# A change to a kernel

A Trainium2 kernel in raw Bass. Each change is traced through the code before it is run; then its result is given, and at the end why.

## The inputs

From the reference program:

~~~python
D_MODEL = 1024
BATCH = 1
SEQ = 512
DEPTH = 2
GRID_W = 64
CTX_LEN = 256
N_MIXERS = 3
RMS_EPS = 1e-6
CONV_WIDTH = 3
HGRN_HEADS = 8
HGRN_HEAD_DIM = D_MODEL // HGRN_HEADS
HGRN_CHUNK = 32
S5_GROUP = 16
S5_GROUPS = D_MODEL // S5_GROUP
S5_STATE = 64
S5_MIN_STEP = 1e-3
S5_MAX_STEP = 1e-1
S5_CLIP = 1e-4
PEER_HEADS = 8
PEER_NKEYS = 128
PEER_EXPERTS = PEER_NKEYS * PEER_NKEYS
PEER_QDIM = 256
PEER_HALF = PEER_QDIM // 2
PEER_TOPK = 16
PEER_BLOCK = 128
PEER_V_SCALE = 0.5
kernel_name = 'hybrid_conv_hgrn2_s5_peer_dit'
_drawn_inputs = setup_inputs
def setup_inputs(seed: int = 0) -> dict:
    key = jax.random.key(seed)
    ks = iter(jax.random.split(key, 40))
    nrm = lambda shape, scale: scale * jax.random.normal(next(ks), shape, jnp.float32)
    n_a, n_b, n_c = (_n_layers_of(kk) for kk in range(N_MIXERS))
    D = D_MODEL
    inv = D ** -0.5
    G, P, GC = S5_GROUPS, S5_STATE, S5_GROUP
    lam_im0 = math.pi * jnp.arange(P, dtype=jnp.float32)
    return {
        'x': nrm((BATCH, SEQ, D), 1.0),
        'c': nrm((BATCH, D), 1.0),
        'ctx': nrm((BATCH, CTX_LEN, D), 1.0),
        'c_ctx': nrm((D,), 1.0),
        'ada_w': nrm((DEPTH, D, 6 * D), 0.5 * inv),
        'ada_b': nrm((DEPTH, 6 * D), 0.02),
        'norm1_g': 1.0 + nrm((DEPTH, D), 0.02),
        'norm2_g': 1.0 + nrm((DEPTH, D), 0.02),
        'conv_w_in': nrm((n_a, D, 3 * D), inv),
        'conv_k': nrm((n_a, CONV_WIDTH, D), CONV_WIDTH ** -0.5),
        'conv_w_out': nrm((n_a, D, D), inv),
        'hgrn_w_in': nrm((n_b, D, 5 * D), inv),
        'hgrn_lb': nrm((DEPTH, 2, D), 0.1),
        'hgrn_norm_g': 1.0 + nrm((n_b, D), 0.02),
        'hgrn_w_out': nrm((n_b, D, D), inv),
        's5_lambda_re': -0.5 + nrm((n_c, 2, G, P), 0.01),
        's5_lambda_im': lam_im0 + nrm((n_c, 2, G, P), 0.01),
        's5_log_step': jax.random.uniform(next(ks), (n_c, 2, G), jnp.float32, math.log(S5_MIN_STEP), math.log(S5_MAX_STEP)),
        's5_b_re': nrm((n_c, G, P, GC), (2 * GC) ** -0.5),
        's5_b_im': nrm((n_c, G, P, GC), (2 * GC) ** -0.5),
        's5_c_re': nrm((n_c, 2, G, GC, P), (2 * P) ** -0.5),
        's5_c_im': nrm((n_c, 2, G, GC, P), (2 * P) ** -0.5),
        's5_d': nrm((n_c, D), 1.0),
        's5_w_glu': nrm((n_c, D, 2 * D), inv),
        'peer_w_q': nrm((DEPTH, D, PEER_HEADS * PEER_QDIM), inv),
        'peer_keys': nrm((DEPTH, PEER_HEADS, 2, PEER_NKEYS, PEER_HALF), PEER_HALF ** -0.5),
        'peer_u': nrm((DEPTH, PEER_EXPERTS, D), inv),
        'peer_v': nrm((DEPTH, PEER_EXPERTS, D), PEER_V_SCALE),
        'final_g': 1.0 + nrm((D,), 0.02),
    }
def setup_inputs(seed=0):
    import zlib
    import numpy as np
    out = dict(_drawn_inputs(seed))
    spreads = {}
    factors = {'ctx': 8.0,
     'c_ctx': 8.0,
     'norm1_g': 2.881,
     'norm2_g': 26.456,
     'hgrn_lb': 8.0,
     'hgrn_norm_g': 42.514,
     'final_g': 2.717}
    for name, (base, spread) in spreads.items():
        noise = np.random.default_rng([zlib.crc32(name.encode()), seed]).standard_normal(out[name].shape)
        drawn = base * np.exp(spread * noise) if base else spread * noise
        out[name] = __import__('jax').numpy.asarray(drawn.astype(out[name].dtype))
    for name, factor in factors.items():
        out[name] = (out[name] * factor).astype(out[name].dtype)
    return out
~~~

## The kernel

This version passes the check below. Parts that the changes do not touch are left out, as marked.

~~~python
from contextlib import ExitStack
import concourse.bass as bass
from concourse import mybir
from concourse.alu_op_type import AluOpType as ALU
ACT = mybir.ActivationFunctionType
AX = mybir.AxisListType
F32 = mybir.dt.float32
F32R = mybir.dt.float32r
BF16 = mybir.dt.bfloat16
U32 = mybir.dt.uint32
P = 128
D = 1024
KC = D // P
SEQ, CTX = 512, 256
TOK = SEQ + CTX
GRID_W = 64
HEADS = 8
TOPK = 16
NKEYS = 128
LISTS = 2 * HEADS
CHUNK = 32
XCH = SEQ // CHUNK
CCH = CTX // CHUNK
NCH = XCH + CCH
EPS = 1e-6
LOWEST = -3.0e38
RAW = 4
SPLIT = 2
STAGE_T = 32
QUAD = 4
# ... lines 31 to 37 stand in the diff
class Trunk:
    def __init__(self, nc, ctx, a):
        self.nc, self.a = nc, a
        def sb(name, shape, dt=F32):
            return ctx.enter_context(nc.sbuf_tensor(name, shape, dt))
        def sem(name):
            return ctx.enter_context(nc.semaphore(name))
        self.own = []
        self.own_ctx = ExitStack()
        self.xT = sb("xT", [P, KC, TOK])
        self.h_hi = sb("h_hi", [P, KC, SEQ], F32R)
        self.h_lo = sb("h_lo", [P, KC, SEQ], F32R)
        self.hc_hi = self.hc_lo = None
        self.raw = sb("w_raw", [P, RAW, D])
        self.w_hi = sb("w_hi", [P, SPLIT, D], F32R)
        self.w_lo = sb("w_lo", [P, SPLIT, D], F32R)
        self.ident = sb("ident", [P, P])
        self.ones = sb("ones", [P, P])
        self.iota = sb("iota", [P, P])
        self.eps = sb("eps", [P, 1])
        self.mod = sb("mod", [P, 2, 2, 48])
        self.gs = sb("gs", [P, 2, 2, 2, KC])
        self.gains = sb("gains", [P, 6, KC])
        self.lb = sb("lb", [P, 2, 2, KC])
        self.psum = ctx.enter_context(nc.psum_tensor("psum", [P, 8, 512], F32))
        self.raw_in = [sem(f"raw_in{i}") for i in range(RAW)]
        self.raw_at = [0] * RAW
        self.rows_in = [sem(f"rows_in{i}") for i in range(max(UBUF, *VBUF))]
        self.rows_at = [0] * len(self.rows_in)
        self.hi_done = sem("w_hi_done")
        self.lo_done = sem("w_lo_done")
        self.tile_done = sem("tile_product_done")
        self.acc_free = [sem(f"acc_free{x}") for x in range(2)]
# ... lines 71 to 76 stand in the diff
    def retire(self):
        with self.nc.Block() as block:
            @block.gpsimd
            def _(pool):
                for s in self.own:
                    pool.sem_clear(s)
        self.own = []
# ... lines 84 to 113 stand in the diff
                pe.matmul(out, wh, lo[:, k], start=False, stop=False)
                last = pe.matmul(out, wl, hi[:, k], start=False, stop=(k == KC - 1))
        if ks[-1] == KC - 1:
            last.then_inc(self.tile_done, 1)
    def wait_product(self, eng, i):
        eng.wait_ge(self.tile_done, i + (self.tiles + SPLIT + 1))
    def acc(self, s, tokens):
        return self.psum[:, self.wide * s:self.wide * s + self.wide, :].rearrange("p b n -> p (b n)")[:, 0:tokens]
    def count_rows(self, n, slots):
        for x in range(slots):
            self.rows_at[x] += 16 * len(range(x, n, slots))
    def end_stage(self, n, n_raw):
        self.tiles += n
        for s in range(n_raw):
            self.raw_at[s] += 16 * n // n_raw
def norm_scales(t, dve, layer, done):
# ... lines 130 to 134 left out
def stage_setup(t):
    nc, a = t.nc, t.a
    with ExitStack() as ctx:
        sb = lambda n, s, d=F32: ctx.enter_context(nc.sbuf_tensor(n, s, d))
# ... lines 139 to 145 left out
        row = sb("mod_row", [2, 6 * D])
# ... lines 147 to 152 left out
        N = 6 * D // 512
        with nc.Block() as block:
# ... lines 155 to 180 left out
            def _(act):
# ... lines 182 to 185 left out
                with act.Fori(0, N // 2) as q:
                    for s in range(2):
                        act.wait_ge(row_mm, q * 2 + (3 + s + 1))
                        act.activation(row[:, bass.ds(q * 1024 + s * 512, 512)], t.psum[0:2, s, :],
                                       ACT.Copy).then_inc(row_out, 1)
            @block.tensor
            def _(pe):
                pe.sem_inc(row_mm, 3)
                pe.sem_inc(row_out, 2)
                pe.sem_inc(t.lo_done, RAW)
                pe.sem_inc(t.tile_done, SPLIT)
# ... lines 197 to 213 left out
            def _(dve):
# ... lines 215 to 217 left out
                dve.tensor_tensor(lbr[:], lbr[:], lbm[:].unsqueeze(1).to_broadcast([P, 2, 2, KC]),
                                  ALU.subtract).then_inc(lb_step, 1)
# ... lines 220 to 229 left out
                dve.tensor_tensor(t.lb[:, 0], lbs[:], lbr[:, 0], ALU.subtract).then_inc(lb_step, 1)
# ... lines 231 to 239 left out
def stage_norm(t, layer, n, tokens):
# ... lines 241 to 245 left out
    with ExitStack() as ctx:
        sb = lambda nm, s, d=F32: ctx.enter_context(nc.sbuf_tensor(nm + tag, s, d))
# ... lines 248 to 254 left out
        xn_done, hi_done, lo_done = (t.sem(s + tag) for s in ("xn_", "hi_", "lo_"))
# ... lines 256 to 258 left out
        with nc.Block() as block:
            @block.scalar
            def _(act):
# ... lines 262 to 266 left out
                act.activation(rs[:], t.acc(0, tokens), ACT.Sqrt, bias=t.eps[:],
                               scale=1.0 / D).then_inc(root, 1)
                if final:
                    return
                for k in range(KC):
                    act.wait_ge(xn_done, len(segs) * (k + 1))
                    for t0, w, c in segs:
                        act.activation(h_hi[c][:, k], xn[:, k % 3, t0:t0 + w], ACT.Identity,
                                       bias=shift(k, c)).then_inc(hi_done, 1)
# ... lines 276 to 284 left out
            def _(dve):
# ... lines 286 to 299 left out
                def scaled(k):
                    if k >= 3:
                        dve.wait_ge(lo_done, len(segs) * (k - 2))
# ... lines 303 to 308 left out
                for k in range(KC):
                    if k + 2 < KC:
                        scaled(k + 2)
                    dve.wait_ge(hi_done, len(segs) * (k + 1))
                    for t0, w, c in segs:
                        dve.scalar_tensor_tensor(out=h_lo[c][:, k], in0=xn[:, k % 3, t0:t0 + w],
                                                 scalar=shift(k, c), in1=h_hi[c][:, k].bitcast(F32),
                                                 op0=ALU.add, op1=ALU.subtract).then_inc(lo_done, 1)
                dve.wait_ge(lo_done, len(segs) * KC)
# ... lines 318 to 326 left out
def stage_conv(t, y_hi, y_lo):
# ... lines 328 to 332 left out
    ADA = 48 * BODY // n
    with ExitStack() as ctx:
        sb = lambda nm, s, d=F32: ctx.enter_context(nc.sbuf_tensor(nm, s, d))
# ... lines 336 to 340 left out
        cond = sb("cond_rows", [P, 2, D])
        aw = sb("ada_rows", [P, ADA_SLOTS, D])
        product = sb("ada_product", [P, D])
        dots = sb("ada_dots", [P, 2, ADA])
        bias = sb("ada_bias1", [P, 2, 48])
        cond_in, cond_done, ada_done, mod_done = (t.sem("ada1_" + x) for x in ("cond_in", "cond", "dots", "mod"))
# ... lines 347 to 351 left out
        with nc.Block() as block:
            @block.sync
            def _(sp):
# ... lines 355 to 357 left out
                with sp.Fori(0, n // BODY) as q:
                    for i in range(BODY):
                        t.load(sp, t.a["conv_w_in"][bass.ds(q * BODY + i, 1)].rearrange("a p n -> p (a n)"),
                               q * BODY + i, i % RAW, RAW, None)
# ... lines 362 to 366 left out
            def _(pool):
                with pool.Fori(0, n // BODY) as q:
                    for i in range(BODY):
                        t.lo(pool, q * BODY + i, i % RAW, i % SPLIT)
            @block.tensor
            def _(pe):
                with pe.Fori(0, n // BODY) as q:
                    for i in range(BODY):
                        t.product(pe, q * BODY + i, i % SPLIT, t.moving(T))
            @block.scalar
            def _(act):
                def evac(q, i):
                    m = i // 3
                    c = q * (BODY // 3) + m
                    if i % 3 == 0:
                        t.wait_product(act, q * BODY + i)
                        act.wait_ge(z_done, c + 1)
                        act.activation(gc[:], t.acc(i % SPLIT, T), ACT.Copy).then_inc(gc_done, 1)
                        act.wait_ge(gc_done, c + 1)
                        act.sem_inc(t.acc_free[i % SPLIT], 1)
                    if i % 3 == 2:
                        act.wait_ge(y_done, c + 1)
                        act.activation(y_hi[:, bass.ds(c, 1), :].rearrange("p a n -> p (a n)"), y[:],
                                       ACT.Copy).then_inc(yhi_done, 1)
                act.wait_ge(cond_in, 16)
                act.activation(cond[:], cond[:], ACT.Silu).then_inc(cond_done, 1)
                with act.Fori(0, n // BODY) as q:
                    for i in range(BODY):
                        t.hi(act, q * BODY + i, i % RAW, i % SPLIT, q * (BODY // RAW) + i // RAW)
# ... lines 396 to 399 left out
            def _(dve):
# ... lines 401 to 405 left out
                def ada(q, j):
# ... lines 407 to 410 left out
                    for c in range(2):
                        dve.tensor_tensor_reduce(row if c else product[:], row, cond[:, c], 1.0, 0.0, ALU.mult,
                                                 ALU.add, dots[:, c, j:j + 1]).then_inc(ada_done, 1)
                with dve.Fori(0, n // BODY) as q:
                    for m in range(BODY // 3):
# ... lines 416 to 446 left out
                        dve.tensor_tensor(y_lo[:, bass.ds(c, 1), :].rearrange("p a n -> p (a n)"), y[:],
                                          y_hi[:, bass.ds(c, 1), :].rearrange("p a n -> p (a n)").bitcast(F32),
                                          ALU.subtract).then_inc(ylo_done, 1)
# ... lines 450 to 452 left out
                    dve.tensor_tensor(t.mod[:, 1, :, bass.ds(q * ADA, ADA)], dots[:],
# ... lines 454 to 459 left out
        t.end_stage(n, RAW)
def stage_mix_out(t, layer, w_name, tokens, moving):
    nc = t.nc
    segs = [(0, SEQ, 0)] + ([(SEQ, CTX, 1)] if tokens == TOK else [])
    with ExitStack() as ctx:
        tmp = ctx.enter_context(nc.sbuf_tensor(f"mix{layer}", [P, 2, tokens], F32))
        copied, added = t.sem(f"mix_copied{layer}"), t.sem(f"mix_added{layer}")
        with nc.Block() as block:
            @block.sync
            def _(sp):
                for i in range(KC):
                    t.load(sp, t.a[w_name][i], i, i % RAW, RAW, None)
            @block.gpsimd
            def _(pool):
                for i in range(KC):
                    t.lo(pool, i, i % RAW, i % SPLIT)
            @block.tensor
            def _(pe):
                for i in range(KC):
                    t.product(pe, i, i % SPLIT, moving)
            @block.scalar
            def _(act):
                def evac(i):
# ... lines 483 to 485 left out
                    act.activation(tmp[:, i % 2], t.acc(i % SPLIT, tokens),
                                   ACT.Copy).then_inc(copied, 1)
                    act.wait_ge(copied, i + 1)
                    act.sem_inc(t.acc_free[i % SPLIT], 1)
                for i in range(KC):
                    t.hi(act, i, i % RAW, i % SPLIT, i // RAW)
# ... lines 492 to 504 left out
        t.end_stage(KC, RAW)
def stage_rank(t, layer, tokens, top, top_i, h_tok):
# ... lines 507 to 510 left out
    with ExitStack() as ctx:
        sb = lambda nm, s, d=F32: ctx.enter_context(nc.sbuf_tensor(nm + tag, s, d))
        keys = sb("keys", [P, LISTS, NKEYS])
        qT = sb("qT", [P, 2, tokens])
        sc = sb("sc", [P, 2, blocks, NKEYS])
# ... lines 516 to 524 left out
        with nc.Block() as block:
            @block.sync
            def _(sp):
                sp.dma_start(keys[:], t.a["peer_keys"][layer]).then_inc(k_in, 16)
                with sp.Fori(0, n // BODY) as q:
                    for i in range(BODY):
                        t.load(sp, t.a[f"peer_w_q{layer}"][bass.ds(q * BODY + i, 1)].rearrange(
                            "a p n -> p (a n)"), q * BODY + i, i % RAW, RAW, None)
            @block.gpsimd
            def _(pool):
                with pool.Fori(0, n // BODY) as q:
                    for i in range(BODY):
                        t.lo(pool, q * BODY + i, i % RAW, i % SPLIT)
            @block.tensor
            def _(pe):
# ... lines 540 to 557 left out
                t.product(pe, 0, 0, t.moving(tokens))
                turn_h(pe)
                with pe.Fori(0, n // BODY - 1) as q:
                    for i in range(BODY):
                        t.product(pe, q * BODY + (i + 1), (i + 1) % SPLIT, t.moving(tokens))
                        scores(q * BODY + i, i)
                for i in range(n - BODY, n):
                    if i + 1 < n:
                        t.product(pe, i + 1, (i + 1) % SPLIT, t.moving(tokens))
                    scores(i, i)
            @block.scalar
            def _(act):
                act.sem_inc(s_done, 1)
                act.sem_inc(taken, 2)
                def query(c, i):
                    t.wait_product(act, c)
                    act.wait_ge(s_mm, c + 1)
                    act.activation(qT[:, i % 2], t.acc(i % SPLIT, tokens),
                                   ACT.Copy).then_inc(q_done, 1)
                    act.wait_ge(q_done, c + 1)
                    act.sem_inc(t.acc_free[i % SPLIT], 1)
                def score(c, i):
                    act.wait_ge(s_mm, c + 3)
                    act.wait_ge(taken, c + 1)
                    for h in range(0, blocks, 4):
                        m = min(4, blocks - h)
                        last = act.activation(sc[:, i % 2, h:h + m], t.psum[:, 4 + h // 4, 0:m * P].rearrange(
                            "p (b k) -> p b k", k=P), ACT.Copy)
# ... lines 586 to 589 left out
                for i in range(SPLIT):
                    t.hi(act, i, i % RAW, i % SPLIT, 0)
                for s in range(S):
                    act.wait_ge(h_turned, s + 1)
                    act.activation(h_tok[:, s], t.psum[:, 6:8, :].rearrange("p b n -> p (b n)"),
                                   ACT.Copy).then_inc(h_tok_done, 1)
                with act.Fori(0, n // BODY - 1) as q:
                    for i in range(BODY):
                        c = q * BODY + i
                        query(c, i)
                        t.hi(act, c + SPLIT, (i + SPLIT) % RAW, i % SPLIT, q + (i + SPLIT) // RAW)
                        score(c, i)
                for i in range(n - BODY, n):
                    query(i, i)
                    if i + SPLIT < n:
                        t.hi(act, i + SPLIT, (i + SPLIT) % RAW, i % SPLIT, (i + SPLIT) // RAW)
                    score(i, i)
            @block.vector
            def _(dve):
                for s in range(S):
                    t0 = tokens - (S - s) * P
                    hi, lo = (t.hc_hi, t.hc_lo) if t0 >= SEQ else (t.h_hi, t.h_lo)
                    at = slice(t0 % SEQ, t0 % SEQ + P)
                    dve.tensor_tensor(h_sum[:, s], hi[:, :, at].bitcast(F32), lo[:, :, at].bitcast(F32),
# ... lines 614 to 641 left out
                        dve.tensor_copy(dst(top_i), i8[:, s].rearrange("p b a k -> p b (a k)")).then_inc(taken_v, 1)
                        dve.wait_ge(taken_v, c * 2 + 2)
                        dve.sem_inc(taken, 1)
        t.end_stage(n, RAW)
def stage_gates(t, layer, tokens, top, top_i, h_tok, idx, weight, g_dram, act_dram):
    nc = t.nc
    S = SPARSE[layer]
    blocks = tokens // P
    dense = blocks - S
    Td = dense * P
    lead = LEAD[layer]
    per = (NKEYS - lead) // dense
    GB = P // 4
    gap = per * KC // GB
    assert lead + dense * per == NKEYS and per * KC == gap * GB
# ... lines 657 to 663 stand in the diff
    with ExitStack() as ctx:
        sb = lambda nm, s, d=F32: ctx.enter_context(nc.sbuf_tensor(nm + tag, s, d))
        cand = sb("cand", [P, HEADS, K, K])
        pick = cand
        best = sb("best", [P, HEADS, K])
        pos = sb("pos", [P, HEADS, K], U32)
        half_u = sb("half_u", [P, 2, HEADS * K], U32)
        half = sb("half", [P, 2, HEADS * K])
        topf = sb("topf", [P, LISTS, K])
        sel = sb("sel", [P, 4, HEADS * K])
        ex = sb("ex", [P, HEADS, K])
        den = sb("den", [P, HEADS])
        gate_T = sb("gate_T", [P, 2, 2, P])
        eq_i = sb("eq_i", [P, EQ, 4, P], F32R)
        eq_j = sb("eq_j", [P, EQ, 4, P], BF16)
        oj = sb("oj", [P, OJ, 2, 4, P], F32R)
        stage = sb("stage", [P, 2, NKEYS, STAGE_T])
# ... lines 681 to 686 stand in the diff
        dv, ex_in, ex_done, h_ready = (t.sem(x + tag) for x in ("dv", "ex_in", "ex_done", "h_ready"))
        sel_ready, sel_T, oh_ready, oj_ready = (t.sem(x + tag) for x in ("sel_ready", "sel_T", "oh_ready", "oj_ready"))
        g_mm, g_cp = (t.sem(x + tag) for x in ("g_mm", "g_cp"))
        stored = [t.sem(f"stored{x}{tag}") for x in range(2)]
        idx_done, u_used, pre_gelu = (t.sem(x + tag) for x in ("idx_done", "u_used", "pre_gelu"))
        u_in, u_at = t.rows_in, list(t.rows_at)
        END = NKEYS * KC
        def start(b):
            return (lead + b * per) * KC
        def at(g):
            return start(g // GB) + g % GB * gap + gap // 2
        group_at = {at(g): g for g in range(dense * GB)}
        turn_at = {start(b) - 12: b for b in range(dense)}
        order = [(lead * KC // 2, True, 0), (lead * KC - 14, False, 0)]
        for b in range(1, max(dense, S)):
            order += [(start(b - 1) + per * KC // 3 * 2 // (2 if b < dense else 1), True, b)] if b < S else []
            order += [(start(b) - 16, False, b)] if b < dense else []
        def dots_by(p):
            p0 = lead * KC // 2 + 16
            return max(0, min(dots, dots * (p - p0) // (END - 16 - p0)))
        turn_h = [next(p for p in range(END) if dots_by(p) >= P * s) for s in range(1, S)]
        def on_pool(c):
            return c < lead or c % 2
        with nc.Block() as block:
            @block.vector
            def _(dve):
                bc = lambda ap, shape: ap.to_broadcast(shape)
                steps, here, dotted, turned = [0], [0], [0], [0]
                def step(ins):
                    steps[0] += 1
                    ins.then_inc(dv, 1)
                    dve.wait_ge(dv, steps[0])
# ... lines 719 to 725 stand in the diff
                        s, r = d // P, d % P
                        if r == 0:
                            dve.wait_ge(h_ready, s + 1)
                        dve.wait_ge(u_in[d % UBUF], u_at[d % UBUF] + 16 * (d // UBUF + 1))
                        row = ubuf[:, d % UBUF].rearrange("p (b n) -> p b n", b=2)
                        dve.scalar_tensor_tensor(out=row, in0=row, scalar=1.0, in1=h_row, op0=ALU.mult,
                                                 op1=ALU.mult,
                                                 accum_out=pre_act[:, s, r:r + 1]).then_inc(u_used, 1)
                        dotted[0] += 1
                def sel_in(b):
                    dve.wait_ge(sel_T, b + 1)
                    if b >= 2:
                        dve.wait_ge(oj_ready, (b - 1) * GB)
                    step(dve.tensor_copy(gate_T[:, b % 2].rearrange("p c x -> p (c x)"),
                                         t.psum[:, 6 + b % 2, 2 * P:4 * P]))
                def one_hots(g):
                    b, r = g // GB, g % GB * 4
                    if g % GB == 0:
                        sel_in(b)
                    if g >= EQ:
                        dve.wait_ge(g_mm, g - EQ + 1)
                        dve.wait_ge(oj_ready, g - EQ + 1)
                    for c, eq in ((0, eq_i), (1, eq_j)):
                        x = t.psum[:, 6 + b % 2, c * P + r:c * P + r + 4]
                        last = dve.tensor_tensor(eq[:, g % EQ], bc(t.iota[:].unsqueeze(1), [P, 4, P]),
                                                 bc(x.unsqueeze(2), [P, 4, P]), ALU.is_equal)
                    last.then_inc(oh_ready, 1)
                def advance(upto):
# ... lines 754 to 760 stand in the diff
                            dots_to(dots_by(p))
                        here[0] += 1
                def select(b, sparse, between):
                    tb = top[:, b].rearrange("p (h c) k -> p h c k", c=2)
                    step(dve.tensor_tensor(cand[:], bc(tb[:, :, 0, :].unsqueeze(3), [P, HEADS, K, K]),
                                           bc(tb[:, :, 1, :].unsqueeze(2), [P, HEADS, K, K]), ALU.add))
                    between()
                    flat = lambda h: cand[:, h].rearrange("p a b -> p (a b)")
                    for part in range(2):
                        o = 8 * part
                        t.settle(dve)
                        for h in range(HEADS):
                            last = dve.max(best[:, h, o:o + 8], flat(h))
                        step(last)
                        between()
# ... lines 776 to 788 left out
                    step(dve.tensor_single_scalar(half_u[:, 1], pf, 15, ALU.bitwise_and))
                    dve.tensor_copy(topf[:], top_i[:, b])
                    step(dve.tensor_copy(half[:], half_u[:]))
                    step(dve.tensor_tensor(ex[:], best[:], bc(best[:, :, 0:1], [P, HEADS, K]), ALU.subtract))
                    dve.sem_inc(ex_in, 1)
                    tf = topf[:].rearrange("p (h c) k -> p h c k", c=2)
                    if turned[0]:
                        dve.wait_ge(sel_T, turned[0])
                    for c in range(2):
                        step(dve.tensor_tensor(
                            pick[:], bc(half[:, c].rearrange("p (h k) -> p h k", k=K).unsqueeze(3), [P, HEADS, K, K]),
                            bc(t.iota[:, 0:K].unsqueeze(1).unsqueeze(1), [P, HEADS, K, K]), ALU.is_equal))
                        between()
                        step(dve.tensor_tensor(pick[:], pick[:], bc(tf[:, :, c, :].unsqueeze(2), [P, HEADS, K, K]),
                                               ALU.mult))
                        between()
# ... lines 805 to 810 stand in the diff
                        calls[0] += 1
                        advance(begin + (end - begin) * calls[0] // 13)
                    select(dense + b if sparse else b, sparse, between)
                    dve.wait_ge(ex_done, n + 1)
                    step(dve.tensor_reduce(den[:], ex[:], AX.X, ALU.add))
                    step(dve.reciprocal(den[:], den[:]))
                    gate = weight[:, b] if sparse else ex[:].rearrange("p h k -> p (h k)")
                    step(dve.tensor_tensor(gate.rearrange("p (h k) -> p h k", k=K), ex[:],
                                           bc(den[:].unsqueeze(2), [P, HEADS, K]), ALU.mult))
                    if sparse:
                        step(dve.scalar_tensor_tensor(out=idx[:, b], in0=sel[:, 1], scalar=float(NKEYS),
                                                      in1=sel[:, 0], op0=ALU.mult, op1=ALU.add))
                        dve.sem_inc(idx_done, 1)
                    else:
                        step(dve.tensor_copy(sel[:, 2].bitcast(F32R), gate))
                        step(dve.tensor_tensor(sel[:, 3].bitcast(F32R), gate, sel[:, 2], ALU.subtract))
# ... lines 827 to 830 left out
                dots_to(dots)
# ... lines 832 to 835 left out
            def _(pe):
# ... lines 837 to 841 left out
                        last = pe.transpose(t.psum[:, 6 + b % 2, c * P:(c + 1) * P], sel[:, c], t.ident[:])
                    last.then_inc(sel_T, 1)
                def group(g):
                    pe.wait_ge(oj_ready, g + 1)
                    if g >= 2:
                        pe.wait_ge(g_cp, g - 1)
                    for j in range(4):
                        for x in range(2):
                            last = pe.matmul(t.psum[:, 4 + g % 2, j * P:(j + 1) * P], eq_i[:, g % EQ, j],
                                             oj[:, g % OJ, x, j], start=(x == 0), stop=(x == 1))
                    last.then_inc(g_mm, 1)
                for c in range(NKEYS):
                    for k in range(KC):
                        p = c * KC + k
                        if p in turn_at:
# ... lines 857 to 863 stand in the diff
                    act.sem_inc(stored[x], 16)
# ... lines 865 to 872 stand in the diff
                    act.sem_inc(t.acc_free[c % SPLIT], 1)
                def scale_group(g):
                    act.wait_ge(oh_ready, g + 1)
                    if g >= OJ:
                        act.wait_ge(g_mm, g - OJ + 1)
                    b, r = g // GB, g % GB * 4
                    for j in range(4):
                        for x in range(2):
                            last = act.activation(oj[:, g % OJ, x, j], eq_j[:, g % EQ, j], ACT.Copy,
                                                  scale=gate_T[:, b % 2, x, r + j:r + j + 1])
                    last.then_inc(oj_ready, 1)
                def store_group(g):
                    s, x = g // STAGE_G, g % STAGE_G
                    if x == 0:
                        act.wait_ge(stored[s % 2], 16 * (s // 2 + 1))
                    act.wait_ge(g_mm, g + 1)
                    act.activation(stage[:, s % 2, :, 4 * x:4 * x + 4],
                                   t.psum[:, 4 + g % 2, :].rearrange("p (t j) -> p j t", j=NKEYS),
                                   ACT.Copy).then_inc(g_cp, 1)
                def exps(n):
                    act.wait_ge(ex_in, n + 1)
                    act.activation(ex[:], ex[:], ACT.Exp).then_inc(ex_done, 1)
                def h_copy(s):
                    if s:
# ... lines 897 to 903 stand in the diff
                exp_at = {ends[n] + (ends[n + 1] - ends[n]) * 8 // 13: n for n in range(blocks)}
                for p in range(END):
                    if p in exp_at:
                        exps(exp_at[p])
                    if p in turn_h:
                        h_copy(turn_h.index(p) + 1)
                    if p + 8 in group_at:
                        scale_group(group_at[p + 8])
                    if p - 2 in group_at:
                        store_group(group_at[p - 2])
                    if p % KC == KC - 1:
                        ahead(p // KC)
                for g in range(dense * GB):
                    if at(g) + 2 >= END:
                        store_group(g)
                for s in range(S):
                    act.wait_ge(u_used, (s + 1) * P)
                    act.activation(pre_act[:, s], pre_act[:, s], ACT.Gelu).then_inc(pre_gelu, 1)
            @block.gpsimd
            def _(pool):
                rows = t.a[f"peer_u_rows{layer}"].rearrange("j i d -> (j i) d")
                asked = 0
# ... lines 926 to 932 stand in the diff
                    while asked < min(dots, upto):
                        d = asked
                        if d % P == 0:
                            pool.wait_ge(idx_done, d // P + 1)
                        if d >= UBUF:
                            pool.wait_ge(u_used, d - UBUF + 1)
                        pool.indirect_dma_start(
                            out=ubuf[:, d % UBUF], out_offset=None, in_=rows,
                            in_offset=bass.IndirectOffsetOnAxis(ap=idx[:, d // P, d % P:d % P + 1],
                                                                axis=0)).then_inc(u_in[d % UBUF], 16)
                        asked += 1
            @block.sync
            def _(sp):
                def load(c):
                    name, x = ("peer_u", c) if c < NKEYS else ("peer_v", c - NKEYS)
                    t.load(sp, t.a[f"{name}{layer}"][x], c, c % RAW, RAW, None)
# ... lines 949 to 952 left out
                                 stage[:, s % 2].rearrange("p (g j) t -> p g (j t)", j=QUAD)).then_inc(stored[s % 2], 16)
                for i in range(RAW):
                    load(i)
                for p in range(END):
                    g = group_at.get(p - 4, 0)
                    if g % STAGE_G == STAGE_G - 1:
                        store(g)
                    if p % KC == KC - 1:
                        c = p // KC
                        sp.wait_ge(gelu_done, c + 1)
                        sp.dma_start(act_dram[c], act_f[:, c % 2]).then_inc(spilled[c % 2], 16)
                        load(c + RAW)
                if at(dense * GB - 1) + 4 >= END:
                    store(dense * GB - 1)
                n = dense * STAGES
# ... lines 968 to 974 stand in the diff
    nc = t.nc
    S = SPARSE[layer]
    Td = tokens - S * P
    NB = VBUF[layer]
    tag = f"e{layer}"
    n = NKEYS
    last_q = n // QUAD - 1
    A = 4
    with ExitStack() as ctx:
        sb = lambda nm, s, d=F32: ctx.enter_context(nc.sbuf_tensor(nm + tag, s, d))
        gt = sb("gt", [P, 2, QUAD * Td])
        act_f = sb("act_f", [P, A, Td])
        a_hi = sb("a_hi", [P, 2, Td], F32R)
        a_lo = sb("a_lo", [P, 2, Td], F32R)
        vbuf = sb("v_rows", [P, NB, D])
        acc = sb("row_sum", [P, S, D])
# ... lines 991 to 995 left out
        with nc.Block() as block:
            @block.sync
            def _(sp):
# ... lines 999 to 1006 left out
                def quad(q, more):
                    for i in range(QUAD):
                        c = q * QUAD + i
                        if more or i < 2:
                            act_load(c + 2, (i + 2) % A)
                        if i == 0 and more:
                            sp.wait_ge(g_in, q * 16 + 16)
                            quad_load(q + 1)
                        if more:
                            t.load(sp, t.a[f"peer_v{layer}"][bass.ds(c + RAW, 1)].rearrange("a p n -> p (a n)"),
                                   c + RAW, i, RAW, None)
# ... lines 1018 to 1037 left out
            def _(pe):
                def quad(q, begin, end):
                    for i in range(QUAD):
                        c, s = q * QUAD + i, i % 2
                        pe.wait_ge(alo_done, c + (A + 1))
                        pe.wait_ge(t.lo_done, c + (t.tiles + RAW + 1))
                        for d in range(KC):
                            vh, vl = (v[:, s, d * P:(d + 1) * P] for v in (t.w_hi, t.w_lo))
# ... lines 1046 to 1049 left out
                        last.then_inc(t.tile_done, 1)
# ... lines 1051 to 1062 left out
            def _(act):
                def high(c, i):
                    act.wait_ge(gated, c + (QUAD + 2))
                    act.wait_ge(t.tile_done, c + (t.tiles + 1))
                    act.activation(a_hi[:, i % 2], act_f[:, i % A], ACT.Copy).then_inc(ahi_done, 1)
                def quad(q, more):
                    for i in range(QUAD):
                        c = q * QUAD + i
                        if more or i < QUAD - 1:
                            high(c + 1, i + 1)
                        if more or i < QUAD - 2:
                            t.hi(act, c + 2, (i + 2) % RAW, i % SPLIT, q + (i + 2) // RAW)
                for i in range(SPLIT):
                    t.hi(act, i, i, i, 0)
# ... lines 1077 to 1082 left out
            def _(dve):
# ... lines 1084 to 1090 left out
                def low(c, x):
                    dve.wait_ge(ahi_done, c + 1)
                    dve.tensor_tensor(a_lo[:, x % 2], act_f[:, x], a_hi[:, x % 2].bitcast(F32),
                                      ALU.subtract).then_inc(alo_done, 1)
                def add_row(q, c, i, s):
                    slot = (i * S + s) % NB
                    turn = 16 * (QUAD * S // NB)
                    dve.wait_ge(v_in[slot], q * turn + (v_at[slot] + 16 * ((i * S + s) // NB + 1)))
                    dve.wait_ge(v_used, c * S + (s + 1))
                    dve.scalar_tensor_tensor(out=acc[:, s], in0=vbuf[:, slot],
                                             scalar=weight[:, s, bass.ds(c, 1)], in1=acc[:, s], op0=ALU.mult,
                                             op1=ALU.add).then_inc(v_used, 1)
                def quad(q, more):
                    for i in range(QUAD):
                        c = q * QUAD + i
                        nxt = more or i < QUAD - 1
                        if nxt:
                            gate(q + (i + 1) // QUAD, c + 1, (i + 1) % QUAD, (i + 1) % A)
                            t.lo(dve, c + 1, (i + 1) % RAW, (i + 1) % SPLIT)
                        add_row(q, c, i, 0)
                        if nxt:
                            low(c + 1, (i + 1) % A)
# ... lines 1113 to 1115 left out
                t.lo(dve, 0, 0, 0)
                low(0, 0)
# ... lines 1118 to 1137 left out
        t.end_stage(n, RAW)
def stage_hgrn(t, y):
# ... lines 1140 to 1151 left out
    with ExitStack() as ctx:
        sb = lambda nm, s, d=F32: ctx.enter_context(nc.sbuf_tensor(nm, s, d))
# ... lines 1154 to 1168 left out
        state = [t.raw[:, N_RAW:RAW].rearrange("p a (c x) -> p (a c) x", x=P), sb("state1", [P, XCH, P])]
# ... lines 1170 to 1185 left out
        with nc.Block() as block:
# ... lines 1187 to 1193 left out
            def _(pool):
# ... lines 1195 to 1216 left out
                def lo(q, j):
                    t.lo(pool, q * BODY + j, j % N_RAW, j % SPLIT)
                def turn(q, u, more):
                    if more:
                        for i in range(PER if more == 1 else PER - SPLIT):
                            lo(q, PER * (u + 1) + SPLIT + i)
                for j in range(PER + SPLIT):
                    lo(0, j)
                turns(pool, turn)
            @block.tensor
            def _(pe):
                def bank(x):
                    return t.psum[:, 4 + x]
                def tile(q, u, i, ks=range(KC)):
                    j = PER * u + i
                    t.product(pe, q * BODY + j, j % SPLIT, t.moving(TOK if i < 3 else SEQ), ks)
# ... lines 1233 to 1250 left out
                def key_values(h, between):
# ... lines 1252 to 1255 left out
                    for x in range(len(KVG)):
                        if between and x:
                            for i, ks in between[x - 1]:
                                tile(*i, ks)
# ... lines 1260 to 1280 left out
                def turn(q, u, more):
                    h = q * 2 + u
                    nxt = lambda i: tile(q, u + 1, i) if more else None
# ... lines 1284 to 1289 left out
                    if more:
# ... lines 1291 to 1298 left out
                    if more:
# ... lines 1300 to 1309 left out
            def _(act):
                def hi(q, j):
                    t.hi(act, q * BODY + j, j % N_RAW, j % SPLIT, q * (BODY // N_RAW) + j // N_RAW)
                def evac(q, u, i, more=1):
# ... lines 1314 to 1318 left out
                    func = (ACT.Sigmoid, ACT.Sigmoid, ACT.Copy, ACT.Silu, ACT.Silu)[i]
# ... lines 1320 to 1323 left out
                    if more == 1 or i < PER - SPLIT:
                        hi(q, j + SPLIT)
                def copy_tokens(h, x):
                    dst = (v_tok, kd_tok[0], kd_tok[1])[x]
                    act.wait_ge(S["tok_mm"], h * 3 + (x + 1))
                    for g0, g1 in ((0, 4), (4, BLK)):
                        last = act.activation(dst[:, g0:g1], t.psum[:, 4 + g0 // 4, 0:(g1 - g0) * P].rearrange(
                            "p (g x) -> p g x", x=P), ACT.Copy)
# ... lines 1332 to 1336 left out
                def turn(q, u, more):
                    h = q * 2 + u
                    nxt = lambda i: evac(q, u + 1, i, more) if more else None
# ... lines 1340 to 1356 left out
                    if more:
# ... lines 1358 to 1362 left out
                    act.activation(o, t.psum[:, 7], ACT.Copy).then_inc(S["o_cp"], 1)
# ... lines 1364 to 1368 left out
                for j in range(SPLIT):
                    hi(0, j)
# ... lines 1371 to 1376 left out
            def _(dve):
# ... lines 1378 to 1391 left out
                def turn(q, u, more):
                    h = q * 2 + u
                    dve.wait_ge(S["q_in"], h + 1)
                    for d in range(2):
                        dve.wait_ge(S["b_done"], h * 2 + (d + 1))
                        dve.tensor_tensor(av(e[d]), bcl(av(b[d])[:, :, LAST[d]:LAST[d] + 1], NCH), av(b[d]),
                                          ALU.subtract).then_inc(S["d2"], 1)
                        dve.tensor_tensor(xv(qm[d]), xv(b[d]), bcl(xv(b[d])[:, :, MID[d]:MID[d] + 1], XCH),
                                          ALU.subtract).then_inc(S["d1"], 1)
# ... lines 1401 to 1423 left out
                    if more:
# ... lines 1425 to 1460 left out
def stage_split(t, y):
    nc = t.nc
    hi_done, lo_done = t.sem("y_hi_done"), t.sem("y_lo_done")
    with nc.Block() as block:
        @block.scalar
        def _(act):
            for k in range(KC):
                act.activation(t.h_hi[:, k, 0:SEQ], y[:, k], ACT.Copy).then_inc(hi_done, 1)
        @block.vector
        def _(dve):
            for k in range(KC):
                dve.wait_ge(hi_done, k + 1)
                dve.tensor_tensor(t.h_lo[:, k, 0:SEQ], y[:, k], t.h_hi[:, k, 0:SEQ].bitcast(F32),
                                  ALU.subtract).then_inc(lo_done, 1)
            dve.wait_ge(lo_done, KC)
def hybrid_trunk(nc, a):
    with ExitStack() as ctx:
# ... lines 1478 to 1481 left out
        act_dram = [nc.dram_tensor(f"acts{i}", [NKEYS, P, T], F32, kind="Internal").ap() for i, T in enumerate(dense)]
        stage_setup(t)
        for layer, tokens in enumerate((TOK, SEQ)):
            with ExitStack() as mix:
# ... lines 1486 to 1493 left out
                else:
# ... lines 1495 to 1497 left out
                    stage_mix_out(t, layer, "hgrn_w_out", tokens, t.moving(SEQ))
            with ExitStack() as pick:
# ... lines 1500 to 1502 left out
                with ExitStack() as lists:
                    sb = lambda n, s, d=F32: lists.enter_context(nc.sbuf_tensor(f"{n}{layer}", s, d))
                    h_tok = sb("h_tok", [P, S, D])
# ... lines 1506 to 1516 left out
def kernel(**inputs):
# ... lines 1518 to 1524 left out
    def tiles(w):
        k, m = w.shape
        return w.reshape(k // P, P, m // P, P).transpose(2, 1, 0, 3).reshape(m // P, P, k)
    def grouped(w, order):
        tl = tiles(w).reshape(-1, KC, P, D)
        return tl[order].transpose(1, 0, 2, 3).reshape(-1, P, D)
    send = {
# ... lines 1532 to 1535 left out
        "ada_w1": i["ada_w"][1].T.reshape(48, P, D),
        "cond_rows": np.broadcast_to(np.stack([i["c"][0].reshape(D), i["c_ctx"].reshape(D)]), (P, 2, D)),
# ... lines 1538 to 1543 left out
        "conv_w_out": tiles(i["conv_w_out"][0]),
        "hgrn_w_in": grouped(i["hgrn_w_in"][0], [2, 3, 1, 0, 4]),
        "hgrn_w_out": tiles(i["hgrn_w_out"][0]),
        "peer_keys": i["peer_keys"].reshape(2, LISTS, NKEYS, P).transpose(0, 3, 1, 2),
    }
    for n in range(2):
        send[f"peer_w_q{n}"] = tiles(i["peer_w_q"][n])
        u = i["peer_u"][n].reshape(NKEYS, NKEYS, KC, P)
        send[f"peer_u{n}"] = u.transpose(1, 3, 2, 0).reshape(NKEYS, P, D)
        send[f"peer_u_rows{n}"] = i["peer_u"][n].reshape(NKEYS, NKEYS, D).transpose(1, 0, 2)
        send[f"peer_v{n}"] = i["peer_v"][n].reshape(NKEYS, NKEYS, D).transpose(1, 0, 2)
# ... lines 1555 to 1562 left out
    return np.ascontiguousarray(out.transpose(2, 1, 0)).reshape(1, SEQ, D)
~~~

## The check

Each version is built for the chip and then run in the instruction-level simulator with its race detector on. The run must end, and the outputs must be finite and agree with the reference within bounds. A version can fail by a data race, a semaphore race, a deadlock, NaN or inf, wrong values, a read of memory that it has not written, or a refusal by the build. The simulator fills memory that was never written with NaN and refuses most reads of bytes that still belong to an earlier tile. The race detector takes semaphore waits and drains, with what follows from them, as order. Queue order serves between TensorE's matmuls and transposes, except in the row-tile case below; on another engine it does not order a compute instruction's write after an earlier compute instruction's read, whatever the distance. It also counts as data races, when nothing orders them, two engines on one PSUM bank and 32-partition quadrant, reads included; two matmuls from different row tiles of one tiling mode into one bank and quadrant; and two Pool instructions in which different Q7 cores both read or both write the same 16 partitions, the cores being counted from each operand's start partition. A wait on an engine's compute instruction covers its earlier compute instructions. Most reads of SBUF or PSUM bytes last written under another tensor's name are refused, padding included.

## Change 1, to the kernel above

~~~diff
--- before.py
+++ after.py
@@ -31,7 +31,7 @@
 GROUPS = NKEYS // QUAD
 SPARSE = (2, 1)
 LEAD = (16, 20)
-UBUF = 5
+UBUF = 4
 VBUF = (8, 4)
 def banks(tokens):
     return [(t0, min(512, tokens - t0)) for t0 in range(0, tokens, 512)]
@@ -71,6 +71,7 @@
         self.settled = sem("settled")
         self.tiles = 0
         self.wide = 2
+        self.more = []
     def sem(self, name):
         self.own.append(self.own_ctx.enter_context(self.nc.semaphore(name)))
         return self.own[-1]
@@ -84,30 +85,33 @@
         self.own_ctx.close()
     def settle(self, eng):
         eng.sem_inc(self.settled, 1)
+    def weights(self, x):
+        if x < SPLIT:
+            return self.w_hi[:, x, :], self.w_lo[:, x, :]
+        return self.more[x - SPLIT]
     def load(self, sp, src, i, slot, n_raw, turn):
         sp.wait_ge(self.lo_done, i + (self.tiles + RAW - n_raw + 1))
         sp.dma_start(self.raw[:, slot, :], src).then_inc(self.raw_in[slot], 16)
     def hi(self, act, i, slot, s, turn):
         act.wait_ge(self.raw_in[slot], turn * 16 + (self.raw_at[slot] + 16))
-        act.wait_ge(self.tile_done, i + (self.tiles + 1))
-        act.activation(self.w_hi[:, s, :], self.raw[:, slot, :], ACT.Copy).then_inc(self.hi_done, 1)
+        act.wait_ge(self.tile_done, i + (self.tiles + 1 - len(self.more)))
+        act.activation(self.weights(s)[0], self.raw[:, slot, :], ACT.Copy).then_inc(self.hi_done, 1)
     def lo(self, pool, i, slot, s):
         pool.wait_ge(self.hi_done, i + (self.tiles + 1))
-        pool.tensor_tensor(self.w_lo[:, s, :], self.raw[:, slot, :], self.w_hi[:, s, :].bitcast(F32),
-                           ALU.subtract).then_inc(self.lo_done, 1)
+        hi, lo = self.weights(s)
+        pool.tensor_tensor(lo, self.raw[:, slot, :], hi.bitcast(F32), ALU.subtract).then_inc(self.lo_done, 1)
     def context_h(self, scope, tag):
         self.hc_hi = scope.enter_context(self.nc.sbuf_tensor("hc_hi" + tag, [P, KC, CTX], F32R))
         self.hc_lo = scope.enter_context(self.nc.sbuf_tensor("hc_lo" + tag, [P, KC, CTX], F32R))
     def moving(self, tokens):
         x = [(self.h_hi[:, :, 0:min(tokens, SEQ)], self.h_lo[:, :, 0:min(tokens, SEQ)])]
         return x + ([(self.hc_hi[:], self.hc_lo[:])] if tokens == TOK else [])
-    def product(self, pe, i, s, moving, ks=range(KC)):
+    def product(self, pe, i, s, moving, ks=range(KC), w=None):
         if ks[0] == 0:
             pe.wait_ge(self.lo_done, i + (self.tiles + RAW + 1))
             pe.wait_ge(self.acc_free[s], i // 2 + (self.tiles // 2 + 1))
         for k in ks:
-            wh = self.w_hi[:, s, k * P:(k + 1) * P]
-            wl = self.w_lo[:, s, k * P:(k + 1) * P]
+            wh, wl = (x[:, k * P:(k + 1) * P] for x in self.weights(s if w is None else w))
             for n, (hi, lo) in enumerate(moving):
                 out = self.psum[:, self.wide * s + n, 0:hi.shape[2]]
                 pe.matmul(out, wh, hi[:, k], start=(k == 0), stop=False)
@@ -657,7 +661,7 @@
     tag = f"g{layer}"
     K = TOPK
     STAGES, STAGE_G = P // STAGE_T, STAGE_T // 4
-    EQ, OJ = 3, 2
+    EQ, OJ, W = 2, 2, SPLIT + 1
     dots = S * P
     moving = t.moving(Td)
     t.wide = 1
@@ -681,6 +685,7 @@
         act_f = sb("act_g", [P, 2, Td])
         ubuf = sb("u_rows", [P, UBUF, D])
         pre_act = sb("pre_act", [P, S, P])
+        t.more = [(sb("w_hi", [P, D], F32R)[:], sb("w_lo", [P, D], F32R)[:])]
         h_row = t.psum[:, 2:4, :]
         gelu_done = t.sem("gelu_done" + tag)
         spilled = [t.sem(f"spilled{x}{tag}") for x in range(2)]
@@ -719,7 +724,7 @@
                 def low(c):
                     if c < NKEYS and not on_pool(c):
                         dve.wait_ge(t.lo_done, c + (t.tiles + RAW))
-                        t.lo(dve, c, c % RAW, c % SPLIT)
+                        t.lo(dve, c, c % RAW, c % W)
                 def dots_to(upto):
                     while dotted[0] < upto:
                         d = dotted[0]
@@ -754,7 +759,7 @@
                     while here[0] < min(upto, END):
                         p = here[0]
                         if p % KC == 0:
-                            low(p // KC + 1)
+                            low(p // KC + 2)
                         if p + 14 in group_at:
                             one_hots(group_at[p + 14])
                         if p % 2:
@@ -805,6 +810,7 @@
                         step(dve.tensor_reduce(sel[:, c].rearrange("p (h k) -> p h k", k=K), pick[:], AX.X, ALU.add))
                         between()
                     return sparse
+                low(1)
                 for n, (end, sparse, b) in enumerate(order):
                     begin, calls = here[0], [0]
                     def between():
@@ -857,7 +863,7 @@
                             turn(turn_at[p])
                         if p in group_at:
                             group(group_at[p])
-                        t.product(pe, c, c % SPLIT, moving, [k])
+                        t.product(pe, c, c % SPLIT, moving, [k], c % W)
             @block.scalar
             def _(act):
                 for x in range(2):
@@ -865,8 +871,8 @@
                     act.sem_inc(spilled[x], 16)
                 def ahead(c):
                     t.wait_product(act, c)
-                    if c + SPLIT < NKEYS:
-                        t.hi(act, c + SPLIT, (c + SPLIT) % RAW, c % SPLIT, (c + SPLIT) // RAW)
+                    if c + W < NKEYS:
+                        t.hi(act, c + W, (c + W) % RAW, c % W, (c + W) // RAW)
                     act.wait_ge(spilled[c % 2], 16 * (c // 2 + 1))
                     act.activation(act_f[:, c % 2], t.acc(c % SPLIT, Td), ACT.Gelu).then_inc(gelu_done, 1)
                     act.wait_ge(gelu_done, c + 1)
@@ -897,7 +903,7 @@
                         act.wait_ge(u_used, s * P)
                     act.activation(h_row, h_tok[:, s].rearrange("p (b n) -> p b n", b=2),
                                    ACT.Copy).then_inc(h_ready, 1)
-                for i in range(SPLIT):
+                for i in range(W):
                     t.hi(act, i, i, i, 0)
                 h_copy(0)
                 ends = [0] + [end for end, _, _ in order]
@@ -926,7 +932,7 @@
                 for c in range(NKEYS):
                     if on_pool(c):
                         pool.wait_ge(t.lo_done, c + (t.tiles + RAW))
-                        t.lo(pool, c, c % RAW, c % SPLIT)
+                        t.lo(pool, c, c % RAW, c % W)
                     upto = dots if c == NKEYS - 1 else dots_by(c * KC) + UBUF
                     if c * KC < lead * KC // 2 + 8:
                         upto = 0
@@ -968,7 +974,7 @@
                 for x in range(2):
                     sp.wait_ge(spilled[x], 16 * (NKEYS // 2 + 1))
                     sp.wait_ge(stored[x], 16 * (n // 2 + 1))
-        t.wide = 2
+        t.wide, t.more = 2, []
         t.count_rows(dots, UBUF)
         t.end_stage(NKEYS, RAW)
 def stage_experts(t, layer, tokens, idx, weight, g_dram, act_dram):
~~~

### Trace

1. Hunks, in order.
   - `UBUF` 5→4: row slots of `ubuf`, `rows_in`, `rows_at`.
   - `self.more`, `weights(x)`: optional extra weight slots.
   - `hi`: the `tile_done` threshold drops by `len(self.more)`. `lo` and `product` take their slot through `weights`; `product` gains `w`.
   - `EQ` 3→2 and `W = 3`: `eq_i`, `eq_j` slots, and the number of weight slots in `stage_gates`.
   - `t.more`: one pair [P, 1024] F32R.
   - DVE `low` uses `c % W`; `low(p // KC + 1)` becomes `low(p // KC + 2)`; a `low(1)` precedes the loop.
   - PE passes `c % W`; ACT `ahead` and the preload use `W`; Pool `lo` uses `c % W`; `t.more` is reset at the end.

2. Names and legality. The new tensors are `w_hig0` and `w_log0` (and g1), distinct from the trunk's `w_hi`, `w_lo`. Is slot 2 written before it is read? `for i in range(W): t.hi(act, i, i, i, 0)` writes its high part under that name. Pool's `lo(2)` writes the low part after `hi_done` reaches 3+tiles, and PE waits for `lo_done`. All operands are SBUF, and the same three-operand subtract is issued on Pool or DVE.

3. Space, bytes per partition. Added: 2 × 4096 = 8192. Freed: `ubuf` 4096, `eq_i` 2048, `eq_j` 1024, together 7168. Net +1024. The allocations of `top`, `top_i` and the scope of `hc_hi`, `hc_lo` stand in lines left out, so no total can be formed. The growth is small.

4. Reuse of a weight slot. `tile_done` starts a stage at tiles+2 (`pe.sem_inc(t.tile_done, SPLIT)`), so product j brings it to tiles+3+j. `hi(i)` now waits for tiles+i, which is product i-3. That is the last reader of slot i%3. For i=0, 1, 2 the wait is tiles, tiles+1, tiles+2, all met at the start. At i=127 it asks for product 124, whose slot 1 equals 127%3. `w_lo` follows through `hi_done`.

5. Raw slots. `load(i)` waits `lo_done >= i+tiles+1`. Since `lo_done` starts at tiles+4, that means lo(i-4) has finished, and lo(i-4) itself waited for hi(i-4). Both readers of raw slot i%4 are covered. `ahead(c)` calls `hi(c+3)` on raw slot (c+3)%4 with turn (c+3)//4, which matches the loads.

6. Accumulator. `product` still uses `s = c % SPLIT` for the bank and `acc_free[s]` for its wait, so only the weights move to three slots. PSUM use is unchanged.

7. `EQ` = 2. In layer 0, `per` = 28 and `gap` = 28·8/32 = 7. `one_hots(g)` runs at at(g)-14 = at(g-2), waiting `g_mm >= g-1`, which group g-2 meets. PE issues that group at the same position from tiles whose lo was issued earlier. ACT scales it 8 positions earlier. The wait also protects `eq_i`, and `oj_ready >= g-1` protects `eq_j`.

8. `UBUF` = 4. With 256 rows each slot takes 64, and `count_rows` adds 64·16 per slot. The dot waits for `u_at + 16*(d//4+1)`. Pool waits `u_used >= d-3`, so the earlier dot of the slot is over. Counts agree.

9. Low parts, ownership. `on_pool(c)` is `c < lead or c % 2`. With lead 16, DVE owns 16, 18, 20 and so on; Pool owns 0–15 and the odd ones. Every lo of tile c first waits `lo_done >= c+tiles+4`, so lo(c-1) must be complete. `low(1)` and the calls up to tile 14 do nothing on DVE. The first real one is `low(16)` at p=112.

10. Question: can DVE's earlier `low` wait on Pool while Pool waits on DVE's dots? At p=8c, c even, DVE calls `low(c+2)`, which needs lo(c+1) from Pool's trip c+1. Pool reaches that trip only after the asks of trip c: `upto = dots_by(c * KC) + UBUF`, with `pool.wait_ge(u_used, d - UBUF + 1)`. The last ask has d = dots_by(8c)+3, so it needs `u_used >= dots_by(8c)`. DVE has by then done only the dots of odd positions through p=8c-1, that is dots_by(8c-1), because `dots_to` stands under `if p % 2`.

11. Numbers for layer 0: S=2, dots=256, p0=64+16=80, END=1024, divisor 1024-16-80=928.
   - c=14: dots_by(112) = 8192//928 = 8 and dots_by(111) = 7936//928 = 8. Equal, so Pool completes trip 14, does lo(15), and `low(16)` passes.
   - c=16: dots_by(128) = 12288//928 = 13, but dots_by(127) = 12032//928 = 12. They differ.

12. Trip 16 by hand. Pool's trip 15 asked up to dots_by(120)+4 = 11+4 = 15. Trip 16 has no lo of its own (16 is DVE's) and asks up to 17. d=15 needs `u_used` 12; d=16 needs 13. DVE enters p=128 with 12 dots done and calls `low(18)` first. That waits `lo_done >= tiles+22`. The tiles 0–16 are done, which gives tiles+4+17 = tiles+21. Only lo(17), Pool's trip 17, supplies the missing count. The 13th dot is due at p=129, behind the blocked wait.

13. Could another path release either side? `u_used` rises only in `dots_to`, called from `advance` and once at the end in the printed code. The lo of tile 17 is issued only by Pool, in program order after the ask of d=16. PE cannot supply it: it needs lo(17) for its own tile 17. In the former order, DVE at odd c called `low(c+1)`, needing lo(c). Pool issues that before the asks of trip c, and the asks of c-1 need only dots_by(8c-8), already done.

14. Remaining: `t.wide, t.more = 2, []` restores the two-slot state after the block, so later stages' thresholds are unaffected.

15. Weighing. The weight slot and one-hot waits hold. The cycle between DVE at p=128 and Pool in trip 16 depends on counts alone, not on timing, and comes in layer 0's gates. Nothing wrong is found before it. The forecast is a deadlock, whichever of the build or the simulator reports it.

Verdict before the run: it deadlocks (chance of passing: 4 in 100).

### Result

The version deadlocked.

~~~text
DeadlockException: Deadlock detected!
simulate(): machine quiescent with 5 timeline(s) still parked — deadlock:
  Core 0: PL waits for DVE, DVE waits for PL.
  The program has branches, so an instruction said to be still to come may never run.
  Core 0: PL is stuck at I-13057 (RegisterMove, just before kernel.py:945): u_usedg0 (Sem194) is 12 and must be >= 13. DVE I-4224 (TensorScalarPtr, kernel.py:736) would add 1, but comes 2 instructions after I-4221, where DVE is stuck; 243 more instructions would add to it.
  Core 0: DVE is stuck at I-4221 (EventSemaphore, just before kernel.py:102): w_lo_done (Sem113) is 69 and must be >= 70. PL I-13061 (TensorTensor, kernel.py:102) would add 1, but comes 3 instructions after I-13057, where PL is stuck; 286 more instructions would add to it.
  Core 0: PE is stuck at I-6174 (EventSemaphore, just before kernel.py:117): w_lo_done (Sem113) is 69 and must be >= 70. PL I-13061 (TensorTensor, kernel.py:102) would add 1, but comes 3 instructions after I-13057, where PL is stuck; 286 more instructions would add to it.
  Core 0: ACT is stuck at I-10523 (EventSemaphore, just before kernel.py:887): oh_readyg0 (Sem187) is 2 and must be >= 3. DVE I-4228 (TensorTensor, kernel.py:755) would add 1, but comes 5 instructions after I-4221, where DVE is stuck; 125 more instructions would add to it.
  Core 0: SP is stuck at I-14263 (DMACopy, kernel.py:969): gelu_doneg0 (Sem178) is 17 and must be >= 18. ACT I-10539 (Activation, kernel.py:877) would add 1, but comes 12 instructions after I-10523, where ACT is stuck; 110 more instructions would add to it.
~~~

## Trying a fix

Steps 10 to 13 found it: Pool's ask needs `u_usedg0` 13 while DVE, at 12, needs `w_lo_done` 70 from Pool's lo(17). Trip c must ask only against dots finished before p=8c; this bound keeps `low(p // KC + 2)` and four row slots.

~~~diff
--- before.py
+++ after.py
@@ -934,5 +934,5 @@
                         pool.wait_ge(t.lo_done, c + (t.tiles + RAW))
                         t.lo(pool, c, c % RAW, c % W)
-                    upto = dots if c == NKEYS - 1 else dots_by(c * KC) + UBUF
+                    upto = dots if c == NKEYS - 1 else dots_by(c * KC - 1) + UBUF
                     if c * KC < lead * KC // 2 + 8:
                         upto = 0
~~~

Trip c now needs at most `dots_by(8c-1)` uses, which DVE has issued before `low(c+2)`. Through p=8c+7 the dots grow by at most 3, so four rows of lead still cover every dot of the trip. The last trip asks for all rows only after its lo. Allocation already passed the build. The remaining risk is a later wait or race that the early deadlock hid, chiefly around two `EQ` slots. Chance of passing: 88 in 100.

The patched version passed the check.

The run confirms that the cycle is gone and that no later wait or race hid behind it in the simulator; the patched version was not run on a chip. The patch cures the fault. It gives up some asking lead: where `dots_by(8c-1)` is below `dots_by(8c)`, one row is asked a trip later, unless both bounds already reach `dots`. "Trip c must ask only" is too strong for odd c: there `low(c + 2)` at p=8c does nothing on DVE, so the asks of trip c need only dots finished before DVE's next waiting call, at p=8c+8. By the same counts, calling `low` after the dots of p=8c+1 would also serve (not run).

## Why change 1 failed

An ask that precedes a low part in Pool's program may demand only dots that DVE has issued before it waits for that low part. The rule comes from the code's own waits and the message. Before the change, the low part that DVE awaited came ahead of the same trip's asks. The Trainium skill's debugging page names an unsatisfiable set of semaphore waits as a cause of kernel hangs, so a chip would hang too (not run).

The trace in hindsight. The forecast was right. Steps 10 to 13 decided it, and they hold: step 12 gives the two counts on which the engines stop, step 11's quotients recount, and step 13's account of the former order holds.

Step 3 could form no space total because allocations are left out. This version built and ran to the deadlock, which settles that doubt. The patched version keeps the third weight slot, `EQ` = 2 and `UBUF` = 4, so the waits of steps 4 to 8 held in that simulator run.

To carry over. When a change makes one engine call further ahead for work that another engine issues in program order, compare, at each call, the count the other engine's earlier waits demand with the count the caller has already produced. Test the trips where a rounded schedule steps up, since an earlier trip can pass.
